# A change to a kernel

A Trainium2 kernel in raw Bass. Each change is traced through the code before it is run; then its result is given, and at the end why.

## The inputs

From the reference program:

~~~python
D_MODEL = 2048
BATCH = 1
SEQ = 512
DEPTH = 1
CTX_LEN = 256
GRID_W = 64
D_MIX = D_MODEL
D_GDN = D_MIX // 2
D_RWKV = D_MIX - D_GDN
GDN_HEAD = 128
GDN_HEADS = D_GDN // GDN_HEAD
RWKV_HEAD = 64
RWKV_HEADS = D_RWKV // RWKV_HEAD
CONV_K = 5
CHUNK = 64
LORA_W = 96
LORA_A = 96
EPS = 1e-6
GN_EPS = 64e-5
GDN_COLS = 4 * D_GDN + 4 * GDN_HEADS
RWKV_SHIFT_COLS = 3 * D_RWKV + 2 * LORA_W + 2 * LORA_A
RWKV_COLS = RWKV_SHIFT_COLS + D_RWKV
IN_COLS = GDN_COLS + RWKV_COLS
_first_inputs = first_inputs
_narrow_inputs = first_inputs
D_MIX_2 = D_MODEL
HEAD_DIM = 64
D_ATTN = D_MIX_2 // 2
D_CONV = D_MIX_2 - D_ATTN
N_Q_HEADS = D_ATTN // HEAD_DIM
N_KV_HEADS = 4
GQA_GROUP = N_Q_HEADS // N_KV_HEADS
D_KV = N_KV_HEADS * HEAD_DIM
WINDOW = 128
BLOCK = 128
CONV_WIDTH = 31
CONV_GROUPS = D_CONV // HEAD_DIM
N_BUCKETS = 32
MAX_DISTANCE = 128
LN_EPS = 1e-5
ALPHA = (2.0 * DEPTH) ** 0.25
BETA = (8.0 * DEPTH) ** -0.25
D_IN = sum(SPLIT_SIZES)
_first_inputs_2 = second_inputs
def setup_inputs(seed=0):
    out = dict(first_inputs(seed))
    for name, value in second_inputs(seed + 1).items():
        if name != "x":
            out[name + "_2"] = value
    return out
def setup_inputs(seed=0):
    import zlib
    import numpy as np
    out = dict(_drawn_inputs(seed))
    spreads = {}
    factors = {'sinks_2': 2.88, 'conv_b_2': 8.0}
    for name, (base, spread) in spreads.items():
        noise = np.random.default_rng([zlib.crc32(name.encode()), seed]).standard_normal(out[name].shape)
        drawn = base * np.exp(spread * noise) if base else spread * noise
        out[name] = jnp.asarray(drawn.astype(out[name].dtype))
    for name, factor in factors.items():
        out[name] = (out[name] * factor).astype(out[name].dtype)
    return out
~~~

## The kernel

This version passes the check below. Parts that the changes do not touch are left out, as marked.

~~~python
import math
from contextlib import ExitStack
import concourse.bass as bass
from concourse import mybir
F32 = mybir.dt.float32
F32R = mybir.dt.float32r
ALU = mybir.AluOpType
ACT = mybir.ActivationFunctionType
AX_X = mybir.AxisListType.X
P = 128
D = 2048
KT = D // P
LAT, CTX = 512, 256
TOK = LAT + CTX
GH = 8
# ... lines 16 to 18 left out
GT = TOK + 4
GC = LAT + 4
UN = 6
EXPM = 0.6065306597126334
GS_N = 2 * TOK + 3 * LAT + 12
RING = 4
HK = KT // 2
# ... lines 26 to 37 left out
def program(nc, io, out):
    ctx = ExitStack()
    with ctx:
        def sb(name, shape, dtype=F32, scope=ctx):
            return scope.enter_context(nc.sbuf_tensor(name, shape, dtype))
        def pb(name, shape):
            return ctx.enter_context(nc.psum_tensor(name, shape, F32))
        def sem(name):
            return ctx.enter_context(nc.semaphore(name))
# ... lines 47 to 51 left out
        RP = sb("RP", [P, PAIRS, R_NPAR])
# ... lines 53 to 57 left out
        first, work = ctx.enter_context(ExitStack()), ctx.enter_context(ExitStack())
        hT = mixers.enter_context(nc.sbuf_tensor("hT", [P, KT, TOK], F32, side="right"))
        ring = sb("ring", [P, RING, HK, P], scope=first)
# ... lines 61 to 65 left out
        pj = [pjl, tp8[:, 0, 0:4].rearrange("p a b -> p (a b)"), pjc]
        C = io["cst_at"]
        ident = cst[:, C["ident"]:C["ident"] + P]
        ones = cst[:, C["ones"]:C["ones"] + P]
# ... lines 70 to 77 left out
        def pr(name, n=1, k=0):
            return par[:, Q[name] + k:Q[name] + k + n]
        gate_rows = nc.dram_tensor("gate_rows", [3, 2, GH, GT], F32, kind="Internal").ap()
# ... lines 81 to 83 left out
        ydram = nc.dram_tensor("ydram", [16, P, LAT], F32, kind="Internal").ap()
# ... lines 85 to 100 left out
        S = {}
# ... lines 102 to 104 left out
        ga_d = nc.dram_tensor("ga_d", [GH, P, 3 * TOK + LAT], F32, kind="Internal").ap()
        gv_d = nc.dram_tensor("gv_d", [GH, P, TOK], F32, kind="Internal").ap()
        gs_d = nc.dram_tensor("gs_d", [GH, P, GS_N], F32, kind="Internal").ap()
        nr_d = nc.dram_tensor("nr_d", [GH, 10, P], F32, kind="Internal").ap()
# ... lines 109 to 135 left out
                env["ring"] = sb("ring_o", [P, RING, HK, P])
# ... lines 137 to 139 left out
                env["bias"] = sb("bias", [P, KT, 256])
# ... lines 141 to 147 left out
def phase_mod(nc, e):
    io, hT, par, cst, gate, mod2, carve, pr = (e[k] for k in ("io", "hT", "par", "cst", "gate", "mod2", "carve", "pr"))
    S, pj, xu, tp8, ones, ident, rows = (e[k] for k in ("S", "pj", "xu", "tp8", "ones", "ident", "rows"))
# ... lines 151 to 154 left out
    sq = carve(2, TOK)
    sums = carve(TOK)
    rstd = carve(TOK)
# ... lines 158 to 161 left out
    eps = carve(1)
# ... lines 163 to 168 left out
    with nc.Block() as block:
# ... lines 170 to 189 left out
        def _(act):
# ... lines 191 to 204 left out
            for k in range(SHARED):
                act.activation(hT[:, k, 0:LAT], hT[:, k, 0:LAT], ACT.Identity, bias=mod[:, k, 0:1],
                               scale=scl[:, k, 0:1]).then_inc(S["a_h"], 1)
# ... lines 208 to 245 left out
            dve.tensor_copy(cs_kept, cs[:]).then_inc(S["a_cs"], 1)
# ... lines 247 to 251 left out
                        dve.tensor_tensor(sums[:], sums[:], sq[:, k % 2], ALU.add).then_inc(S["a_add"], 1)
                    else:
                        dve.wait_ge(e["w_used"], RING)
                        dve.tensor_copy(sums[:], sq[:, 0]).then_inc(S["a_add"], 1)
# ... lines 256 to 260 left out
                    dve.tensor_tensor(hT[:, k], hT[:, k], rstd[:], ALU.mult).then_inc(S["a_xn"], 1)
# ... lines 262 to 264 left out
                    dve.tensor_copy(modr[0:3, b], xu[b][0:3, :]).then_inc(S["a_row"], 1)
                dve.wait_ge(S["a_turn"], i * 2 + 2)
                dve.tensor_copy(modc[:, i * 8:i * 8 + 8].rearrange("p (b n) s -> p b n s", b=2), turned[:, :, :, 0:3]).then_inc(S["a_mc"], 1)
# ... lines 268 to 285 left out
def phase_gates(nc, e):
    io, hT, carve, S, pj, rows = (e[k] for k in ("io", "hT", "carve", "S", "pj", "rows"))
# ... lines 288 to 307 left out
    with nc.Block() as block:
# ... lines 309 to 356 left out
        def _(dve):
            n = [0]
            def link(ins):
                n[0] += 1
                ins.then_inc(S["b_v"], 1)
                dve.wait_ge(S["b_v"], n[0])
# ... lines 363 to 383 left out
            for d in range(2):
                first = 15 if d else 0
# ... lines 386 to 428 left out
def delta_core(nc, e, free):
    io, S, xu, tp, pjl, pjc, ident, ones, lmask, incl, pr = (
        e[k] for k in ("io", "S", "xu", "tp", "pjl", "pjc", "ident", "ones", "lmask", "incl", "pr"))
    gc, gate_rows, ydram, ga_d, gv_d, gs_d = (e[k] for k in ("gc", "gate_rows", "ydram", "ga_d", "gv_d", "gs_d"))
# ... lines 433 to 436 left out
    def carver(name):
        at, view = [0], free[name]
# ... lines 439 to 446 left out
    soon, carve, last = carver("soon"), carver("then"), carver("last")
    A = soon(3 * TOK + LAT)
# ... lines 449 to 459 left out
    KL = [carve(2, UN, P) for _ in range(2)]
# ... lines 461 to 463 left out
    oT, sq, nr, ybuf = last(LAT), last(LAT), last(LAT), last(LAT)
    eps = carve(1)
    KBG = [g[:, 0:2 * TOK].rearrange("p (d t) -> p d t", d=2) for g in GS]
    QG = [g[:, 2 * TOK:2 * TOK + 2 * LAT].rearrange("p (d t) -> p d t", d=2) for g in GS]
# ... lines 468 to 697 left out
    def delta_vector(dve):
        n_ = [0]
        def link(ins):
            n_[0] += 1
            ins.then_inc(S["g_v"], 1)
            dve.wait_ge(S["g_v"], n_[0])
# ... lines 704 to 738 left out
        def invert(b, n):
# ... lines 740 to 758 left out
            elif n in (G_VALUES, G_KEYS):
                w = n - G_VALUES
                dve.wait_ge(S["g_vk"], 2 * b + w + 1)
                for d in range(2):
                    dst, c = (KL[b % 2][:, d], tail[b % 3][:, d]) if w else (bV[b % 2][:, d], gc[:, b, 2 + d])
# ... lines 764 to 837 left out
def stream(sp, e, src, half, tiles, start=0):
    ring, w_loaded, w_used = e["ring"], e["w_loaded"], e["w_used"]
# ... lines 840 to 844 left out
DONE = 2
def split_weights(pool, e, done, loaded, first, halves_n):
    S, ring, w_loaded, w_used = (e[k] for k in ("S", "ring", "w_loaded", "w_used"))
# ... lines 848 to 859 left out
    S, high, low, w_used = (e[k] for k in ("S", "high", "low", "w_used"))
# ... lines 861 to 878 left out
R_SPREAD, R_BT, R_NEXT, R_LC, R_CT, R_MB, R_MC, R_TURNED, R_DONE = 0, 0, 1, 2, 4, 6, 9, 5, 12
# ... lines 880 to 889 left out
    for d, dst in enumerate((LBr[0:48], LB[64:112])):
# ... lines 891 to 935 left out
def half_tile(pe, e, lat, ctxp, s, hf):
    high, low, wh, wl = (e[k] for k in ("high", "low", "wh", "wl"))
    for k in range(HK):
        kk = hf * HK + k
        for n, (w, a) in enumerate(((wh, high), (wh, low), (wl, high))):
            first, final = kk == 0 and n == 0, kk == KT - 1 and n == 2
# ... lines 942 to 946 left out
    S = e["S"]
# ... lines 948 to 952 left out
    S = e["S"]
# ... lines 954 to 969 left out
def phase_proj(nc, e):
    io, carve, S, pj, xu, tp8, blk, istk, rst, RP, pr = (
# ... lines 972 to 983 left out
    sq, nr = cs, gn
# ... lines 985 to 991 left out
    raw = carve(3, GT + 4)
    zraw = carve(LAT)
# ... lines 994 to 996 left out
    KB, EG, KBG = carve(2, GT), carve(2, GT), carve(2, GT)
    QG = carve(2, LAT)
    gsg, gz = KBG[:, 0], QG[:, 0]
# ... lines 1000 to 1002 left out
    eps = carve(1)
    gate_rows, nr_d, ga_d, gv_d, gs_d, ones, ident = (
# ... lines 1005 to 1019 left out
    with nc.Block() as block:
# ... lines 1021 to 1025 left out
        def _(sp):
# ... lines 1027 to 1084 left out
            def both(dst, src, sem):
                sp.dma_start(dst[:, ..., 0:LAT], src[:, ..., 0:LAT]).then_inc(S[sem], 16)
                sp.dma_start(dst[:, ..., LAT:TOK], src[:, ..., GC:GT]).then_inc(S[sem], 16)
            def store_head(h):
                both(ga_d[h, :, 0:TOK], qkv[:, 1], "q_st")
                both(ga_d[h, :, TOK:3 * TOK].rearrange("p (d t) -> p d t", d=2), KB, "q_st")
                both(gs_d[h, :, 0:2 * TOK].rearrange("p (d t) -> p d t", d=2), KBG, "q_st")
                sp.dma_start(ga_d[h, :, 3 * TOK:3 * TOK + LAT], qkv[:, 0, 0:LAT]).then_inc(S["q_st"], 16)
                sp.dma_start(gs_d[h, :, 2 * TOK:2 * TOK + 2 * LAT].rearrange("p (d t) -> p d t", d=2), QG).then_inc(S["q_st"], 16)
                sp.dma_start(gs_d[h, :, GS_N - 12:GS_N].rearrange("p (d u) -> p d u", d=2), egl).then_inc(S["q_st"], 16)
# ... lines 1095 to 1098 left out
            def norms_of(h):
# ... lines 1100 to 1102 left out
                for dst, c0, c1 in ((sqq, 0, 4), (sqk[:, 0:LAT], 4, 8), (sqk[:, GC:GT], 8, 10)):
                    sp.dma_start(dst, nr_d[h, c0:c1].rearrange("c t -> (c t)").partition_broadcast(P)).then_inc(S["q_nl"], 16)
            def head(h):
# ... lines 1106 to 1117 stand in the diff
                    rows_of(h + 1)
                    if after:
                        halves_of(t + 4, 0, 3)
# ... lines 1121 to 1127 left out
            with sp.Fori(0, PAIRS - 1) as i:
# ... lines 1129 to 1134 left out
            sp.wait_ge(S["q_zs"], 16 * GH)
        @block.tensor
        def _(pe):
            def tile(t, j, ctx, which=(0, 1)):
                b = j % 2
                for hf in which:
# ... lines 1141 to 1152 left out
            def head_norms(h):
                pe.wait_ge(S["q_sq"], 2 * h + 2)
                for c in range(4):
                    pe.matmul(col[:, c:c + 1], sqq[:, c * P:c * P + P], ones[:, 0:1], start=True, stop=True)
# ... lines 1157 to 1219 left out
        def _(act):
# ... lines 1221 to 1230 left out
            def scaled(h, j):
                src, dst = raws[j], mixed[j]
# ... lines 1233 to 1275 left out
            def head_square(h, j):
                m = GT if j else LAT
                act.wait_ge(S["q_silu"], 3 * h + j + 1)
                act.activation((sqk if j else sqq)[:, 0:m], qkv[:, j, 0:m], ACT.Square).then_inc(S["q_sq"], 1)
            def next_head(h, t, n, between):
                weights(n + 4)
                if h:
                    act.wait_ge(S["q_zz"], h)
# ... lines 1284 to 1310 left out
                act.activation(ncol, col, ACT.Sqrt, bias=eps[:]).then_inc(S["q_nc"], 1)
                head_sigmoid(h, 2)
                act.wait_ge(S["q_tr"], h + 1)
                act.activation(rowsb[0:10], nrT[0:10], ACT.Copy).then_inc(S["q_rw"], 1)
# ... lines 1315 to 1321 stand in the diff
                if i:
                    act.wait_ge(S["p_x"], i * 2)
                act.activation(nr[:, 0:LAT], ctxs[0][:, 0:LAT], ACT.Sqrt, bias=eps[:]).then_inc(S["p_rt"], 1)
                act.activation(nr[:, LAT:TOK], ctxs[1][:, 0:CTX], ACT.Sqrt, bias=eps[:]).then_inc(S["p_rt"], 1)
# ... lines 1326 to 1407 left out
        def _(dve):
            n = [0]
            def link(ins):
                n[0] += 1
                ins.then_inc(S["p_v"], 1)
                dve.wait_ge(S["p_v"], n[0])
# ... lines 1414 to 1455 left out
            def head_conv(h, j):
                m = GT if j else LAT
                dve.wait_ge(S["q_ps"], 3 * h + j + 1)
                for o in range(1, CONVK):
                    ins = dve.scalar_tensor_tensor(qkv[:, j, 0:m], raw[:, j, o:o + m], hp(h, 5 * j + o), qkv[:, j, 0:m], ALU.mult, ALU.add)
# ... lines 1461 to 1464 left out
            def head_silu(h, j):
                m = GT if j else LAT
                dve.wait_ge(S["q_sig"], 4 * h + j + 1)
                dve.tensor_tensor(qkv[:, j, 0:m], qkv[:, j, 0:m], gsg[:, 0:m], ALU.mult).then_inc(S["q_silu"], 1)
            def next_head(h, m):
# ... lines 1470 to 1478 left out
                head_conv(h, 2)
                dve.wait_ge(S["q_nc"], h + 1)
# ... lines 1481 to 1490 stand in the diff
                if more:
                    weights(m + 2)
# ... lines 1493 to 1496 left out
                dve.wait_ge(S["q_rows"], 64 * (h + 1))
                for d in range(2):
# ... lines 1499 to 1511 stand in the diff
                    next_head(h + 1, m)
            def period(i):
                m = 16 + 8 * i
                dve.wait_ge(S["p_rt"], i * 2 + 2)
                link(dve.reciprocal(nr, nr))
# ... lines 1517 to 1521 left out
                if i == PAIRS - 1:
                    dve.wait_ge(S["p_lo"], 2 * PAIRS)
                    dve.memset(raw[:], 0.0).then_inc(S["q_v0"], 1)
# ... lines 1525 to 1548 left out
            dve.memset(eps[:], 1e-6).then_inc(S["p_v0"], 1)
# ... lines 1550 to 1587 left out
def phase_rwkv(nc, e):
    io, carve, S, pj, xu, tp8, istk, RP = (
# ... lines 1590 to 1592 left out
    NL = [r_lat(0), r_lat(1)]
    unit = 2 * UN * P
    KA, BX, CX = ([carve(2, UN, 64) for _ in range(2)] for _ in range(3))
# ... lines 1596 to 1600 left out
    KX, V, BT, CT, LC, TT = ([carve(2, UN, 64) for _ in range(2)] for _ in range(6))
    RX, MB, MC = ([carve(2, NL[hh], 64) for hh in range(2)] for _ in range(3))
# ... lines 1603 to 1618 left out
    mean, rstd = carve(8), carve(8)
    eps = carve(1)
# ... lines 1621 to 1629 left out
    outs = [b[:, 0:LAT].rearrange("p (c t) -> p c t", t=64) for b in (pj[2], pj[0])]
# ... lines 1631 to 1633 left out
    SET = 64
# ... lines 1635 to 1649 left out
    def set_there(eng, a):
        if a:
            eng.wait_ge(S["r_lp"], a * SET)
        else:
            eng.wait_ge(S["r_ls"], SET)
# ... lines 1655 to 1657 left out
        return m // 2 * 13 + m % 2 * 6 + j + 1
    with nc.Block() as block:
        @block.gpsimd
# ... lines 1661 to 1666 stand in the diff
                pool.dma_start(late[:, x % LATE], io["w_ada"][8 + x // 16, :, x % 16]).then_inc(S[f"r_lw{x % LATE}"], 16)
        @block.sync
        def _(sp):
            def load_a(a, of=(0, 1, 2)):
                for q in of:
                    dst = (KA, BX, CX)[q][a % 2]
                    sp.dma_start(dst[:].rearrange("p d u t -> p (d u t)"),
                                 rk_d[a // 2, a % 2, q].rearrange("p d u t -> p (d u t)")).then_inc(S[("r_la", "r_lc")[a % 2]], 16)
# ... lines 1675 to 1678 left out
            def blocks_there(a):
                sp.wait_ge(S["r_pa"], a * 2 + 2)
                blocks_out(sp, e, S, "r", a, LT[a % 2], range(4))
                blocks_in(sp, e, S, "r", a, LBr, LB)
            def blocks_back(a):
                inverse_out(sp, e, S, "r", a, ZBr, ZB)
# ... lines 1685 to 1692 stand in the diff
                if a + 1 < 2 * PAIRS:
                    sp.wait_ge(S["r_q"], a * 6)
                    load_a(a + 1)
# ... lines 1696 to 1701 left out
        def _(pe):
            delta_start, delta_rest = delta_tensor(pe)
            def done(last, sem):
                for ins in last:
                    ins.then_inc(S[sem], 1)
            def products(a):
# ... lines 1708 to 1714 stand in the diff
                    done(last, "r_p")
            def group(a, name):
                hh, o = a % 2, bank(a, name)
                if name == "BT":
# ... lines 1719 to 1724 stand in the diff
                elif name == "MB":
                    pe.wait_ge(S["r_pe"], a * 2 + 2)
                    set_there(pe, a)
# ... lines 1728 to 1834 left out
            def pair(i, more, first=False):
                def fill0(n):
                    prepare(i * 2 + 1, n)
                    if n == OUT_AT and not first:
                        heads_out(i - 1)
                def fill1(n):
                    if more:
# ... lines 1842 to 1852 left out
            pair(PAIRS - 1, False)
            delta_rest(lambda: heads_out(PAIRS - 1))
# ... lines 1855 to 1863 stand in the diff
                    act.wait_ge(S["r_p"], a * 8 + 2 * d if a else 2 * d + 2)
                    act.activation(LT[a % 2][:, d], o[:, d], ACT.Copy).then_inc(S["r_pa"], 1)
                act.wait_ge(S["r_pa"], a * 2 + 2)
                blocks_out(act, e, S, "r", a, LT[a % 2], range(4, 8))
            def prepare(a, n):
                if n in (R_BT, R_CT):
                    dst, name = (BT, "BT") if n == R_BT else (CT, "CT")
                    act.wait_ge(S["r_p"], a * 8 + (6 if n == R_BT else 12 if a + 1 < 2 * PAIRS else 8))
                    act.activation(dst[a % 2][:], bank(a, name), ACT.Copy).then_inc(S["r_pe"], 1)
                if n in R_TURN:
                    l = R_TURN.index(n)
                    o, b = bank(a, f"turn{l}"), 8 << l
                    for d in range(2):
                        act.wait_ge(S["r_tr"], a * 2 * NT + l * 4 + 2 * d + 2)
                        t, s = (halves(TT[a % 2][:, d], b, 1 - d), halves(o[:, d], b, 1 - d)) if l else (T[:, d], o[:, d])
                        act.activation(t, s, ACT.Copy).then_inc(S["r_tt"], 1)
                if n == R_NEXT and a + 1 < 2 * PAIRS:
                    products(a + 1)
            def scan(i, hh, fill):
                m = i * 2 + hh
                for j in range(UN):
# ... lines 1885 to 1887 left out
                    act.activation(W[:], W_, ACT.Copy, scale=-1.0).then_inc(S["r_wc"], 1)
# ... lines 1889 to 1892 left out
            def heads_out(i, n):
                if n == 0:
                    act.wait_ge(S["r_oc"], i + 1)
                    act.activation(osq[:].rearrange("p c t -> p (c t)"), Oc[:].rearrange("p c t -> p (c t)"), ACT.Square).then_inc(S["r_sq"], 1)
                elif n == 1:
                    act.wait_ge(S["r_vr"], i + 1)
                    act.activation(rstd[:], rstd[:], ACT.Sqrt, bias=eps[:], scale=1.0 / 64).then_inc(S["r_sd"], 1)
# ... lines 1900 to 1926 left out
        def _(dve):
            delta_start, delta_rest = delta_vector(dve)
            n_ = [0]
            def link(ins):
                n_[0] += 1
                ins.then_inc(S["r_v"], 1)
                dve.wait_ge(S["r_v"], n_[0])
# ... lines 1934 to 1937 left out
            def group(a, name, n):
                hh, o = a % 2, bank(a, name)
                dve.wait_ge(S["r_q"], a * 6 + 2 * n + 2)
                dst, mask, nu = {"LC": (LC, strict64, UN), "MB": (MB, incl64, NL[hh]), "MC": (MC, incl64, NL[hh])}[name]
# ... lines 1942 to 1975 left out
            def later(m, n):
                which = 0 if m < 4 else 2
# ... lines 1978 to 2053 left out
def phase_out(nc, e):
    io, carve, S, pj, gate, mod2, pr, ones = (e[k] for k in ("io", "carve", "S", "pj", "gate", "mod2", "pr", "ones"))
# ... lines 2056 to 2058 left out
    X = carve(KT, LAT)
    whole = carve(KT, LAT)
    sq = carve(2, LAT)
    rstd = carve(LAT)
# ... lines 2063 to 2065 left out
    eps = carve(1)
    half = io["base_o"]
    banks = [pj[0][:, 0:LAT], e["xu"][0][:, 0:LAT]]
    kv_banks = banks + [e["xu"][1][:, 0:LAT], pj[2][:, 0:LAT]]
    ring, w_loaded = e["ring"], e["w_loaded"]
# ... lines 2071 to 2177 left out
EARLY = 4
def phase_two(nc, e):
    io, ring, carve, S, pj, xu, tp8, pr, ones, ident, mod2, out = (
        e[k] for k in ("io", "ring", "carve", "S", "pj", "xu", "tp8", "pr", "ones", "ident", "mod2", "out"))
    w_loaded, w_used = e["w_loaded"], e["w_used"]
    high, low, bias = e["high"], e["low"], e["bias"]
    x_at = e["at"][0]
    Y = carve(8, LAT)
    uc = carve(8, LAT)
    X = e["arena"][:, x_at:x_at + KT * LAT].rearrange("p (k t) -> p k t", k=KT)
# ... lines 2188 to 2203 left out
    gcv = bias[:].rearrange("p a b -> p (a b)").rearrange("p (k t) -> p k t", t=LAT)
    sq = carve(2, LAT)
    mean, rstd = carve(LAT), carve(LAT)
    graw = carve(2, LAT)
# ... lines 2208 to 2210 left out
    eps = carve(1)
    yc = carve(LAT)
    xsum = carve(LAT)
    half = io["base_2"]
    wb = loads(half)
    A = 0
    BODY = 16
    half_g = half + A + 4 * BODY
    half_p = half_g + 16 + EARLY
    banks = [pj[0][:, 0:LAT], xu[0][:, 0:LAT]]
    half_o = half_p - EARLY
    early = [tp8[:, t // 2].rearrange("p (h a) b -> p h (a b)", h=2)[:, t % 2] for t in range(EARLY)]
# ... lines 2223 to 2225 left out
    with nc.Block() as block:
# ... lines 2227 to 2270 left out
        def _(pe):
            P0 = pj[0][:, 0:LAT]
# ... lines 2273 to 2277 left out
            for i in range(4):
# ... lines 2279 to 2283 left out
                    column_tile(pe, e, "n_done", P0, half + A + i * BODY + 2 * t + 1)
# ... lines 2285 to 2301 left out
                def values(h):
# ... lines 2303 to 2306 left out
                    for n in range(4):
                        o = pj[2][hs, n * P:n * P + P]
# ... lines 2309 to 2334 left out
                values(3)
            pe.wait_ge(S["n_ev"], 1 + 32)
            for t in range(8):
# ... lines 2338 to 2343 stand in the diff
                    c, kk = slice(k * P, k * P + P), hf * HK + k
                    if n < EARLY:
                        pe.wait_ge(S["n_ysl"], kk + 1)
                    pe.matmul(lat, e["parts"][0][:, n % 2, c], high[:, kk], start=kk == 0, stop=False)
# ... lines 2348 to 2372 stand in the diff
            pe.wait_ge(S["n_ysl"], KT)
            for n in range(EARLY):
                half_column(early[n], 1, EARLY + n, KT - 1)
            with pe.Fori(2, KT // 2) as i:
                for t in range(2):
                    pe.wait_ge(S["z_r"], 1 + i * 2 + t)
                    column_tile(pe, e, "n_done", banks[t], half_o + i * RING + 2 * t + 1)
            pe.wait_ge(S["z_xs"], KT)
            pe.matmul(pj[2][:, 0:LAT], ones, xsum[:], start=True, stop=True).then_inc(S["z_s"], 1)
            for k in range(KT):
                pe.wait_ge(S["z_sq"], 8 + k + 1)
                last = pe.matmul(pj[2][:, 0:LAT], ones, sq[:, k % 2], start=k == 0, stop=k == KT - 1)
                last.then_inc(S["z_ss"], 1)
        @block.scalar
        def _(act):
            P0 = pj[0][:, 0:LAT]
            for n in range(2):
                act.wait_ge(w_loaded[n], loads(half) + 16)
                act.activation(e["parts"][0][:, n], ring[:, n].rearrange("p k c -> p (k c)"), ACT.Copy).then_inc(S["n_hi"], 1)
            for j in range(2):
                for g in (2 * j, 2 * j + 1):
                    a = 64 * (g % 2)
                    last = act.activation(kT[a:a + 64, g], (P0, xu[0][:, 0:LAT])[j][a:a + 64], ACT.Copy)
                last.then_inc(S["n_kv"], 1)
            for j in range(2):
                act.activation(qs[:, j], (xu[1][:, 0:LAT], pj[2][:, 0:LAT])[j], ACT.Copy).then_inc(S["n_kv"], 1)
            act.wait_ge(S["n_vt"], 1)
            for j in range(2):
                act.activation(V[:, :, j * P:j * P + P], tp8[:, j, 0:4], ACT.Copy).then_inc(S["n_kv"], 1)
            act.wait_ge(S["n_dup"], 64)
            act.wait_ge(S["n_kv"], 6)
            def rounded(n):
                act.wait_ge(w_loaded[n % RING], loads(half) + 16 + n // RING * 16)
                if n >= 2:
                    act.wait_ge(S["n_done"], DONE + n - 1)
                act.activation(e["parts"][0][:, n % 2], ring[:, n % RING].rearrange("p k c -> p (k c)"), ACT.Copy).then_inc(S["n_hi"], 1)
            def ahead(t, which):
                if 2 * t + 2 + which < 4 * BODY:
                    rounded(2 * t + 2 + which)
            for i in range(4):
# ... lines 2413 to 2444 left out
                act.wait_ge(S["n_done"], hw + 6)
                if i:
                    act.wait_ge(S["n_u"], i * 2)
                act.activation(ab[:], P0, ACT.Copy).then_inc(S["n_ev"], 1)
# ... lines 2449 to 2452 left out
                act.wait_ge(S["n_done"], hw + 8)
                act.activation(sb_[:], P0, ACT.Sigmoid).then_inc(S["n_ev"], 1)
# ... lines 2455 to 2457 left out
                act.wait_ge(S["n_done"], hw + 10)
                act.wait_ge(S["n_u"], i * 2 + 1)
                act.activation(ab[:], P0, ACT.Copy).then_inc(S["n_ev"], 1)
# ... lines 2461 to 2464 left out
                act.wait_ge(S["n_done"], hw + 12)
                act.activation(sb_[:], P0, ACT.Sigmoid).then_inc(S["n_ev"], 1)
# ... lines 2467 to 2470 left out
                act.wait_ge(S["n_done"], hw + 14)
                act.wait_ge(S["n_y"], 1 + i * 2)
                act.activation(ga[:], P0, ACT.Copy)
                act.activation(gs[:], P0, ACT.Sigmoid).then_inc(S["n_ev"], 1)
# ... lines 2475 to 2477 left out
                act.wait_ge(S["n_done"], hw + 16)
                act.wait_ge(S["n_y"], 1 + i * 2 + 1)
                act.activation(ga[:], P0, ACT.Copy)
# ... lines 2481 to 2504 stand in the diff
                    act.wait_ge(S["z_u"], k - 1)
                act.activation(sa_[:, k % 2], uc[:, k], ACT.Sigmoid, bias=pr("cln", 16)[:, 8 + k:9 + k], scale=pr("cln", 16)[:, k:k + 1])
                act.activation(uc[:, k], uc[:, k], ACT.Identity, bias=pr("cln", 16)[:, 8 + k:9 + k], scale=pr("cln", 16)[:, k:k + 1]).then_inc(S["z_i"], 1)
            with act.Fori(0, 2) as i:
                for t in range(4):
                    y8 = bass.ds(i * 4 + t + 8, 1)
                    act.wait_ge(S["z_y"], 1 + i * 4 + t + 1)
                    act.activation(high[:, y8].rearrange("p a t -> p (a t)"), yc[:], ACT.Copy).then_inc(S["n_ysh"], 1)
# ... lines 2513 to 2519 stand in the diff
        @block.vector
        def _(dve):
# ... lines 2522 to 2527 left out
            def link(ins):
                n[0] += 1
                ins.then_inc(S["n_v"], 1)
                dve.wait_ge(S["n_v"], n[0])
            def rows(i, h):
# ... lines 2533 to 2535 left out
                b = bias[:, i * 4 + h:i * 4 + h + 1]
# ... lines 2537 to 2542 left out
            def norm(i, h):
                dve.wait_ge(S["n_x"], i * 4 + h + 1)
                link(dve.tensor_tensor(sm[:], sm[:], es[:], ALU.add))
                link(dve.reciprocal(rd[:], sm[:]))
                dve.tensor_tensor(sc[:], sc[:], rd.unsqueeze(2).to_broadcast([P, 4, 256]), ALU.mult).then_inc(S["n_p"], 1)
            def unit(u):
                dve.wait_ge(S["n_ev"], 1 + u // 2 * 8 + 4 + 2 * (u % 2))
                if u >= 2:
                    dve.wait_ge(S["n_cv"], 1 + u - 1)
                dve.tensor_tensor(ub[u % 2][:, 30:], ab[:], sb_[:], ALU.mult).then_inc(S["n_u"], 1)
            def conv(u, a, b):
                w, x = cw[:, u], ub[u % 2]
                for o in range(a, b):
                    if o == 0:
                        dve.wait_ge(S["n_u"], u + 1)
                        if u:
                            dve.wait_ge(S["n_cv"], 1 + u)
                        link(dve.tensor_scalar(ca[:], x[:, 0:LAT], w[:, 0:1], w[:, 31:32], ALU.mult, ALU.add))
                    elif o < 30:
                        link(dve.scalar_tensor_tensor(ca[:], x[:, o:o + LAT], w[:, o:o + 1], ca[:], ALU.mult, ALU.add))
                    else:
                        dve.scalar_tensor_tensor(uc[:, u], x[:, o:o + LAT], w[:, o:o + 1], ca[:], ALU.mult, ALU.add).then_inc(S["n_cv"], 1)
            def gate(i, j):
# ... lines 2566 to 2568 left out
                dve.tensor_tensor(Y[:, i * 2 + j], at_[:, j], ga[:], ALU.mult).then_inc(S["n_y"], 1)
            for i in range(4):
                u = 2 * i
                def before(a, b):
                    if i:
                        conv(u - 1, a, b)
# ... lines 2575 to 2587 left out
                conv(u, 0, 9)
                rows(i, 2)
                conv(u, 9, 11)
                norm(i, 2)
                conv(u, 11, 13)
                rows(i, 3)
                conv(u, 13, 15)
                norm(i, 3)
                unit(u + 1)
                conv(u, 15, 20)
                gate(i, 0)
                conv(u, 20, 31)
            conv(7, 0, 4)
            gate(3, 1)
            dve.memset(eps[:], 1e-5).then_inc(S["n_v0"], 1)
# ... lines 2603 to 2636 stand in the diff
            with dve.Fori(0, 2) as i:
                for t in range(4):
# ... lines 2639 to 2645 stand in the diff
                                      ALU.subtract).then_inc(S["n_ysl"], 1)
                    dve.wait_ge(S["n_ysl"], 8 + i * 4 + t + 1)
            dve.wait_ge(S["n_xs"], 16)
            for t in range(EARLY):
                dve.wait_ge(S["n_done"], DONE + A + 4 * BODY + 16 + EARLY + t + 1)
                dve.scalar_tensor_tensor(X[:, t], early[t], mod2[:, 32 + t:33 + t], X[:, t], ALU.mult, ALU.add).then_inc(S["z_r"], 1)
                dve.wait_ge(S["z_r"], 2 + t + 1)
                if t:
                    dve.wait_ge(S["z_xs"], t)
                    dve.tensor_tensor(xsum[:], xsum[:], X[:, t], ALU.add).then_inc(S["z_xs"], 1)
                else:
                    dve.tensor_copy(xsum[:], X[:, 0]).then_inc(S["z_xs"], 1)
            with dve.Fori(2, KT // 2) as i:
                for t in range(2):
                    dve.wait_ge(S["n_done"], DONE + A + 4 * BODY + 16 + i * RING + 2 * t + 2)
                    x = X[:, bass.ds(i * 2 + t, 1)].rearrange("p a t -> p (a t)")
                    dve.scalar_tensor_tensor(x, banks[t], mod2[:, bass.ds(i * 2 + t + 32, 1)], x, ALU.mult, ALU.add).then_inc(S["z_r"], 1)
                    dve.wait_ge(S["z_r"], 2 + i * 2 + t + 1)
# ... lines 2664 to 2673 stand in the diff
p_bs p_bv p_bz p_cs p_done p_ev p_ex p_hi p_ka p_kr p_lo p_lw p_mix p_mv p_out p_pre p_rk p_rt p_sg p_split p_sq p_ss p_th p_v p_v0 p_vc p_vs p_vt p_vx p_w0 p_w1 p_x p_zs r_b16 r_ds r_la r_lc r_lb r_ls r_lp r_m r_o r_oc r_p r_pa r_pe r_q r_s r_sa r_sac r_sd r_sq r_st r_t r_tr r_tt r_u r_v r_v0 r_vr r_w r_wc r_x r_xs r_y r_yt r_yx r_z r_zero r_zs r_lu r_lw0 r_lw1 r_lw2 r_lw3 r_h1 r_h2 r_h3 r_h4 r_fl r_fb r_zm r_pd
o_y0 o_y1 o_y2 o_y3 o_y4 o_y5 o_y6 o_y7 o_w o_x o_xx o_r o_ss o_sq o_v o_rt o_n o_h o_b o_bd o_bm o_done o_doneh o_yh o_yl o_hh o_hl
n_done n_doneh n_hi n_vt n_ysh n_ysl n_xa n_xs n_pw n_kv n_dup n_ev n_at n_sc n_p n_tr n_pt n_pv n_y n_ks n_cv n_m n_x n_u n_v0 n_v
z_g z_gm z_xs z_s z_sq z_ss z_u z_y z_r z_c z_rt z_n z_i z_m z_rr z_o z_st""".split()
def constants():
# ... lines 2679 to 2688 left out
    add("ones", np.ones((P, P)))
# ... lines 2690 to 2727 left out
    base = np.concatenate([r[:, None] // 16 == np.arange(8)[None], tt // 16 == np.arange(4)[None], m64, lm64.reshape(P, -1)],
# ... lines 2729 to 2832 left out
~~~

## The check

Each version is built for the chip and then run in the instruction-level simulator with its race detector on. The run must end, and the outputs must be finite and agree with the reference within bounds. A version can fail by a data race, a semaphore race, a deadlock, NaN or inf, wrong values, a read of memory that it has not written, or a refusal by the build. The simulator fills memory that was never written with NaN and refuses most reads of bytes that still belong to an earlier tile.

## Change 1, to the kernel above

~~~diff
--- before.py
+++ after.py
@@ -1106,12 +1106,15 @@
                 t, more, after = 40 + 4 * h, h < GH - 1, h < GH - 2
                 sp.wait_ge(S["q_silu"], 3 * h + 3)
                 both(gv_d[h], qkv[:, 2], "q_vs")
-                sp.wait_ge(S["q_zz"], h + 1)
-                sp.dma_start(gs_d[h, :, GS_N - 12 - LAT:GS_N - 12], gz).then_inc(S["q_zs"], 16)
                 if more:
+                    sp.wait_ge(S["q_zz"], h + 1)
+                    sp.dma_start(gs_d[h, :, GS_N - 12 - LAT:GS_N - 12], gz).then_inc(S["q_zs"], 16)
                     halves_of(t, 4, 6)
                 sp.wait_ge(S["q_pre"], h + 1)
                 store_head(h)
+                if not more:
+                    sp.wait_ge(S["q_zz"], h + 1)
+                    sp.dma_start(gs_d[h, :, GS_N - 12 - LAT:GS_N - 12], zraw).then_inc(S["q_zs"], 16)
                 if more:
                     halves_of(t, 6, 8)
                     sp.wait_ge(S["q_st"], 9 * 16 * (h + 1))
@@ -1315,7 +1318,7 @@
                 weights(n + 9)
                 head_raw(t + 3, 3)
                 act.wait_ge(S["q_silu"], 3 * h + 3)
-                act.activation(gsg[:, 0:LAT], zraw, ACT.Sigmoid).then_inc(S["q_sig"], 1)
+                act.activation(gsg[:, 0:LAT] if h < GH - 1 else raw[:, 0, 0:LAT], zraw, ACT.Sigmoid).then_inc(S["q_sig"], 1)
             def period(i):
                 n, t = 16 + 8 * i, 8 + 4 * i
                 act.wait_ge(S["p_ss"], i + 1)
@@ -1481,10 +1484,11 @@
                 dve.reciprocal(ncol, ncol).then_inc(S["q_rc"], 1)
                 head_silu(h, 2)
                 weights(m + 9)
-                dve.wait_ge(S["q_sig"], 4 * h + 4)
-                if h:
-                    dve.wait_ge(S["q_zs"], 16 * h)
-                dve.tensor_tensor(gz, zraw, gsg[:, 0:LAT], ALU.mult).then_inc(S["q_zz"], 1)
+                if h < GH - 1:
+                    dve.wait_ge(S["q_sig"], 4 * h + 4)
+                    if h:
+                        dve.wait_ge(S["q_zs"], 16 * h)
+                    dve.tensor_tensor(gz, zraw, gsg[:, 0:LAT], ALU.mult).then_inc(S["q_zz"], 1)
             def head(h):
                 m = 16 + 8 * (PAIRS + h)
                 more = h < GH - 1
@@ -1499,13 +1503,16 @@
                     link(dve.tensor_tensor(KB[:, d], KB[:, d], qkv[:, 1], ALU.mult))
                 for d in range(2):
                     dve.tensor_tensor(KBG[:, d], KB[:, d], EG[:, d], ALU.mult)
-                dve.wait_ge(S["q_zs"], 16 * (h + 1))
+                dve.wait_ge(S["q_zs"], 16 * (h + 1 if more else h))
                 for d in range(2):
                     end = 0 if d else P - 1
                     dve.tensor_tensor(QG[:, d], qkv[:, 0, 0:LAT], EG[:, d, 0:LAT], ALU.mult)
                     dve.tensor_copy(egl[:, d, 0:4], EG[:, d, end:LAT:P])
                     last = dve.tensor_copy(egl[:, d, 4:6], EG[:, d, GC + end:GT:P])
                 last.then_inc(S["q_pre"], 1)
+                if not more:
+                    dve.wait_ge(S["q_sig"], 4 * h + 4)
+                    dve.tensor_tensor(zraw, zraw, raw[:, 0, 0:LAT], ALU.mult).then_inc(S["q_zz"], 1)
                 if more:
                     weights(m + 4)
                     weights(m + 5)
@@ -1661,6 +1668,7 @@
         def _(pool):
             for n, name in enumerate(("r_y", "r_st")):
                 pool.memset(unused[:, n:n + 1], 0.0).then_inc(S[name], 1)
+            pool.wait_ge(S["r_ls"], SET)
             for x in range(256):
                 if x >= LATE:
                     pool.wait_ge(S["r_lu"], x - LATE + 1)
@@ -1685,8 +1693,8 @@
                 inverse_in(sp, e, S, "r", a, Z)
             load_a(0, (0, 1))
             sp.dma_start(bmask, io["base16"]).then_inc(S["r_b16"], 16)
+            blocks_there(0)
             load_a(1)
-            blocks_there(0)
             blocks_back(0)
             for a in range(1, 2 * PAIRS):
                 blocks_there(a)
@@ -1708,7 +1716,7 @@
                 o = bank(a - 1, "next")
                 if a:
                     pe.wait_ge(S["r_pe"], a * 2 - 1)
-                pe.wait_ge(S[("r_la", "r_lc")[a % 2]], a // 2 * 48 + 48)
+                pe.wait_ge(S[("r_la", "r_lc")[a % 2]], a // 2 * 48 + (48 if a else 32))
                 for d in range(2):
                     for u in range(UN):
                         last = [pe.matmul(o[hs, d, u], BX[a % 2][hs, d, u], KA[a % 2][hs, d, u], start=True, stop=True) for hs in HEADS]
@@ -1719,6 +1727,8 @@
                     if a:
                         pe.wait_ge(S["r_t"], a * NT)
                 elif name == "LC":
+                    if a == 0:
+                        pe.wait_ge(S["r_la"], 48)
                     pe.wait_ge(S["r_tt"], a * NT + 2)
                 elif name == "CT":
                     pe.wait_ge(S["r_pd"], a * 3 + 1)
@@ -1855,9 +1865,10 @@
         @block.scalar
         def _(act):
             delta_start, delta_rest = delta_scalar(act)
+            act.wait_ge(S["r_v0"], 2)
+            act.wait_ge(S["r_la"], 32)
             act.dma_start(CX[0][:].rearrange("p d u t -> p (d u t)"), rk_d[0, 0, 2].rearrange("p d u t -> p (d u t)")).then_inc(S["r_la"], 16)
             load_set(act, 0, S["r_ls"])
-            act.wait_ge(S["r_v0"], 2)
             def products(a):
                 o = bank(a - 1, "next")
                 for d in range(2):
@@ -2338,6 +2349,9 @@
                 if t >= 2:
                     pe.wait_ge(S["z_g"], t)
                 column_tile(pe, e, "n_done", banks[t % 2], half_g + 2 * t + 1)
+                if t == 6:
+                    pe.wait_ge(S["z_us"], 1)
+                    pe.matmul(pj[2][:, 0:LAT], ones, xsum[:], start=True, stop=True).then_inc(S["z_s"], 1)
             def half_column(lat, hf, n, last_k):
                 pe.wait_ge(w_used, half_o + n + 1)
                 for k in range(HK):
@@ -2348,25 +2362,19 @@
                     pe.matmul(lat, e["parts"][0][:, n % 2, c], low[:, kk], start=False, stop=False)
                     last = pe.matmul(lat, e["parts"][1][:, n % 2, c], high[:, kk], start=False, stop=kk == last_k)
                 last.then_inc(S["n_done"], 1)
-            for k in range(8):
-                pe.wait_ge(S["n_cv"], 1 + k + 1)
-                last = pe.matmul(pj[2][:, 0:LAT], ones, uc[:, k], start=k == 0, stop=k == 7)
-            last.then_inc(S["z_s"], 1)
-            half_column(early[0], 0, 0, -1)
-            for k in range(8):
-                pe.wait_ge(S["z_sq"], k + 1)
-                last = pe.matmul(pj[2][:, 0:LAT], ones, sq[:, k % 2], start=k == 0, stop=k == 7)
-                last.then_inc(S["z_ss"], 1)
-            for n in range(1, EARLY):
+            for n in range(EARLY):
                 half_column(early[n], 0, n, -1)
+                if n == 0:
+                    pe.wait_ge(S["z_a"], 8)
+                    pe.matmul(pj[2][:, 0:LAT], ones, xsum[:], start=True, stop=True).then_inc(S["z_ss"], 1)
             pe.wait_ge(S["z_g"], 1 + 8)
             for t in range(8):
-                pe.wait_ge(S["z_y"], 1 + t)
+                pe.wait_ge(S["z_y"], t if t else 1)
                 pe.wait_ge(w_loaded[t % 4], loads(half_p) + (t // 4 + 1) * 16)
                 for k in range(8):
                     if t == 0:
                         pe.wait_ge(S["z_u"], k + 1)
-                    last = pe.matmul(P0, ring[:, t % 4, k], uc[:, k], start=k == 0, stop=k == 7)
+                    last = pe.matmul(banks[t % 2], ring[:, t % 4, k], uc[:, k], start=k == 0, stop=k == 7)
                 last.then_inc(S["n_pw"], 1)
             pe.wait_ge(S["z_y"], 1 + 8)
             pe.wait_ge(S["n_y"], 1 + 8)
@@ -2481,24 +2489,28 @@
                 act.activation(gs[:], P0, ACT.Sigmoid).then_inc(S["n_ev"], 1)
                 ahead(T + 7, 1)
                 heads(1)
-            with act.Fori(0, 4) as i:
-                for t in range(2):
-                    act.wait_ge(S["n_done"], DONE + A + 4 * BODY + i * RING + 2 * t + 2)
-                    act.wait_ge(S["z_gm"], 1 + i * 2 + t)
-                    act.activation(graw[:, 0], banks[t], ACT.Copy)
-                    act.activation(graw[:, 1], banks[t], ACT.Sigmoid).then_inc(S["z_g"], 1)
-            def norm_squares(n, view, base):
-                for k in range(n):
-                    act.wait_ge(S["z_c"], base + k + 1)
-                    if base + k >= 2:
-                        act.wait_ge(S["z_ss"], base + k - 1)
-                    act.activation(sq[:, k % 2], view[:, k], ACT.Square).then_inc(S["z_sq"], 1)
-                act.wait_ge(S["z_ss"], base + n)
-                act.activation(rstd[:], pj[2][:, 0:LAT], ACT.Sqrt, bias=eps[:], scale=1.0 / (n * P)).then_inc(S["z_rt"], 1)
+            def raw(t):
+                act.wait_ge(S["n_done"], DONE + A + 4 * BODY + 2 * t + 2)
+                act.wait_ge(S["z_gm"], 1 + t)
+                act.activation(graw[:, 0], banks[t % 2], ACT.Copy)
+                act.activation(graw[:, 1], banks[t % 2], ACT.Sigmoid).then_inc(S["z_g"], 1)
+            def square(k, view, base):
+                if base + k >= 2:
+                    act.wait_ge(S["z_a"], base + k - 1)
+                act.activation(sq[:, k % 2], view[:, k], ACT.Square).then_inc(S["z_sq"], 1)
+            for t in range(6):
+                raw(t)
+            for k in range(8):
+                act.wait_ge(S["z_c"], k + 1)
+                square(k, uc, 0)
+            raw(6)
             act.wait_ge(S["n_y"], 1 + 8)
+            act.wait_ge(S["n_done"], DONE + A + 4 * BODY + 16)
             for k in range(8):
                 act.activation(high[:, k], Y[:, k], ACT.Copy).then_inc(S["n_ysh"], 1)
-            norm_squares(8, uc, 0)
+            raw(7)
+            act.wait_ge(S["z_ss"], 1)
+            act.activation(rstd[:], pj[2][:, 0:LAT], ACT.Sqrt, bias=eps[:], scale=1.0 / (8 * P)).then_inc(S["z_rt"], 1)
             for k in range(8):
                 act.wait_ge(S["z_n"], k + 1)
                 if k >= 2:
@@ -2513,7 +2525,13 @@
             act.wait_ge(S["n_xa"], 32)
             for k in range(KT):
                 act.activation(X[:, k], X[:, k], ACT.Copy, scale=ALPHA).then_inc(S["n_xs"], 1)
-            norm_squares(KT, X, 8)
+            for k in range(KT):
+                act.wait_ge(S["z_c"], 8 + k + 1)
+                if k >= 2:
+                    act.wait_ge(S["z_ss"], 1 + k - 1)
+                act.activation(sq[:, k % 2], X[:, k], ACT.Square).then_inc(S["z_sq"], 1)
+            act.wait_ge(S["z_ss"], 1 + KT)
+            act.activation(rstd[:], pj[2][:, 0:LAT], ACT.Sqrt, bias=eps[:], scale=1.0 / D).then_inc(S["z_rt"], 1)
             for k in range(KT):
                 act.wait_ge(S["z_n"], 8 + k + 1)
                 act.activation(X[:, k], X[:, k], ACT.Identity, bias=pr("ln2", 32)[:, 16 + k:17 + k], scale=pr("ln2", 32)[:, k:k + 1]).then_inc(S["z_o"], 1)
@@ -2603,34 +2621,46 @@
             def product(k):
                 dve.wait_ge(S["z_g"], 1 + k + 1)
                 dve.tensor_tensor(gcv[:, k], graw[:, 0], graw[:, 1], ALU.mult).then_inc(S["z_gm"], 1)
+            def squares_sum(k, dst, base, first):
+                dve.wait_ge(S["z_sq"], base + k + 1)
+                if k == first:
+                    dve.tensor_copy(dst, sq[:, k % 2]).then_inc(S["z_a"], 1)
+                else:
+                    dve.wait_ge(S["z_a"], base + k)
+                    dve.tensor_tensor(dst, dst, sq[:, k % 2], ALU.add).then_inc(S["z_a"], 1)
             product(0)
-            conv(7, 4, 9)
+            conv(7, 4, 12)
             product(1)
-            conv(7, 9, 14)
+            conv(7, 12, 20)
             product(2)
-            conv(7, 14, 20)
+            conv(7, 20, 28)
             product(3)
-            conv(7, 20, 31)
-            for k in range(4, 8):
-                product(k)
+            conv(7, 28, 31)
             dve.wait_ge(S["n_cv"], 1 + 8)
-            dve.wait_ge(S["n_y"], 1 + 8)
-            def norm_rows(n, view, base, which):
-                dve.wait_ge(S["z_s"], which)
-                dve.tensor_scalar(mean[:], pj[2][:, 0:LAT], 1.0 / (n * P), None, ALU.mult).then_inc(S["z_m"], 1)
-                dve.wait_ge(S["z_m"], which)
-                for k in range(n):
-                    dve.tensor_tensor(view[:, k], view[:, k], mean[:], ALU.subtract).then_inc(S["z_c"], 1)
-                dve.wait_ge(S["z_rt"], which)
-                dve.reciprocal(rstd[:], rstd[:]).then_inc(S["z_rr"], 1)
-                dve.wait_ge(S["z_rr"], which)
-                dve.wait_ge(S["z_c"], base + n)
-                for k in range(n):
-                    dve.tensor_tensor(view[:, k], view[:, k], rstd[:], ALU.mult).then_inc(S["z_n"], 1)
+            link(dve.tensor_tensor(xsum[:], uc[:, 0], uc[:, 1], ALU.add))
+            for k in range(2, 7):
+                link(dve.tensor_tensor(xsum[:], xsum[:], uc[:, k], ALU.add))
+            dve.tensor_tensor(xsum[:], xsum[:], uc[:, 7], ALU.add).then_inc(S["z_us"], 1)
+            product(4)
+            dve.wait_ge(S["z_s"], 1)
+            dve.tensor_scalar(mean[:], pj[2][:, 0:LAT], 1.0 / (8 * P), None, ALU.mult).then_inc(S["z_m"], 1)
+            dve.wait_ge(S["z_m"], 1)
+            for k in range(8):
+                dve.tensor_tensor(uc[:, k], uc[:, k], mean[:], ALU.subtract).then_inc(S["z_c"], 1)
+            product(5)
+            for k in range(8):
+                squares_sum(k, xsum[:], 0, 0)
+            product(6)
             for k in range(8):
                 dve.wait_ge(S["n_ysh"], k + 1)
                 dve.tensor_tensor(low[:, k], Y[:, k], high[:, k].bitcast(F32), ALU.subtract).then_inc(S["n_ysl"], 1)
-            norm_rows(8, uc, 0, 1)
+            product(7)
+            dve.wait_ge(S["z_rt"], 1)
+            dve.reciprocal(rstd[:], rstd[:]).then_inc(S["z_rr"], 1)
+            dve.wait_ge(S["z_rr"], 1)
+            dve.wait_ge(S["z_c"], 8)
+            for k in range(8):
+                dve.tensor_tensor(uc[:, k], uc[:, k], rstd[:], ALU.mult).then_inc(S["z_n"], 1)
             for k in range(8):
                 dve.wait_ge(S["z_i"], k + 1)
                 dve.tensor_tensor(uc[:, k], uc[:, k], sa_[:, k % 2], ALU.mult).then_inc(S["z_u"], 1)
@@ -2639,7 +2669,7 @@
                     k = bass.ds(i * 4 + t, 1)
                     y8 = bass.ds(i * 4 + t + 8, 1)
                     dve.wait_ge(S["n_pw"], 1 + i * RING + t + 1)
-                    dve.scalar_tensor_tensor(yc[:], pj[0][:, 0:LAT], pr("b_pw", 8)[:, k], gcv[:, k].rearrange("p a t -> p (a t)"),
+                    dve.scalar_tensor_tensor(yc[:], banks[t % 2], pr("b_pw", 8)[:, k], gcv[:, k].rearrange("p a t -> p (a t)"),
                                              ALU.add, ALU.mult).then_inc(S["z_y"], 1)
                     dve.wait_ge(S["n_ysh"], 8 + i * 4 + t + 1)
                     dve.tensor_tensor(low[:, y8].rearrange("p a t -> p (a t)"), yc[:], high[:, y8].rearrange("p a t -> p (a t)").bitcast(F32),
@@ -2664,10 +2694,20 @@
                     dve.wait_ge(S["z_xs"], i * 2 + t)
                     dve.tensor_tensor(xsum[:], xsum[:], x, ALU.add).then_inc(S["z_xs"], 1)
             dve.wait_ge(S["z_r"], 2 + KT)
-            norm_rows(KT, X, 8, 2)
+            dve.wait_ge(S["z_s"], 2)
+            dve.tensor_scalar(mean[:], pj[2][:, 0:LAT], 1.0 / D, None, ALU.mult).then_inc(S["z_m"], 1)
+            dve.wait_ge(S["z_m"], 2)
+            for k in range(KT):
+                dve.tensor_tensor(X[:, k], X[:, k], mean[:], ALU.subtract).then_inc(S["z_c"], 1)
+            dve.wait_ge(S["z_rt"], 2)
+            dve.reciprocal(rstd[:], rstd[:]).then_inc(S["z_rr"], 1)
+            dve.wait_ge(S["z_rr"], 2)
+            dve.wait_ge(S["z_c"], 8 + KT)
+            for k in range(KT):
+                dve.tensor_tensor(X[:, k], X[:, k], rstd[:], ALU.mult).then_inc(S["z_n"], 1)
 PHASES = [(phase_mod, "a"), (phase_gates, "b"), (phase_proj, "pq"), (phase_rwkv, "rg"),
           (phase_out, "o"), (phase_two, "nz")]
-SEMS = """a_par a_cst a_rows a_zero a_add a_x a_sig a_sq a_ss a_eps a_rt a_scl a_xn a_h a_hc a_cs a_mc a_d a_used a_row a_turn a_w0 a_w1 a_w2 a_w3 a_w4 a_w5 a_w6 a_w7
+SEMS = """z_us z_a a_par a_cst a_rows a_zero a_add a_x a_sig a_sq a_ss a_eps a_rt a_scl a_xn a_h a_hc a_cs a_mc a_d a_used a_row a_turn a_w0 a_w1 a_w2 a_w3 a_w4 a_w5 a_w6 a_w7
 b_h b_l b_z b_w b_out b_scan b_x b_p b_tr b_ea b_y b_v b_gc b_ex b_eg
 g_b16 g_d g_ds g_e g_la g_lc g_lg g_lt g_ltc g_lv g_m g_mt g_mtc g_o g_oo g_rt g_s g_sa g_sac g_sh g_md g_sq g_ss g_st g_t g_tr g_tt g_u g_v g_v0 g_vk g_vkc g_w g_wc g_x g_xs g_y g_z g_h1 g_h2 g_h3 g_h4 g_fl g_fb g_zm
 q_conv q_nc q_nl q_ns q_pre q_ps q_rc q_rows q_rw q_sig q_silu q_sq q_ss q_st q_v0 q_vs q_zs q_zz q_tr
~~~

### Trace

1. Inventory, in diff order.
- proj SP: for h=7, the gate store moves after `store_head` and reads `zraw`.
- proj ACT: for h=7, the sigmoid lands in `raw[:, 0, 0:LAT]`.
- proj DVE: the `gz` product is limited to h<7, the `q_zs` wait at h=7 falls from 128 to 112, and the `zraw` product comes last.
- rwkv: Pool waits `r_ls`. SP does `blocks_there(0)` before `load_a(1)`. PE waits `r_la` 32, then 48 at LC. ACT waits `r_v0` and `r_la` 32 before its loads.
- phase_two PE: one sum matmul at t==6, one squares matmul after `half_column` 0, pointwise output in alternating `banks`.
- phase_two ACT and DVE: the gate, norm and high/low work is interleaved, with `xsum` as adder. New semaphores are `z_us` and `z_a`, and `z_ss` is rebased from 8 to 1.

2. proj, h=7: does the sigmoid overwrite `raw[:, 0]` while a conv reads it? ACT waits `q_silu` ≥ 24, so all three silus of head 7 are done. Each silu follows its conv on DVE. No later head loads `raw`. Closed.

3. KBG[:,0] is `gsg`. At h=7 DVE writes KBG without having waited `q_sig` 32. The fourth sigmoid no longer targets `gsg`, and the third was awaited by `head_silu(7, 2)` with `q_sig` ≥ 31. No ACT write of `gsg` is outstanding.

4. QG[:,0] is `gz`. At h=7 DVE waits `q_zs` 112, which is seven stores for h=0..6, all from `gz`. The eighth store reads `zraw`. The earlier QG store of head 6 is covered: `q_rows` ≥ 512 needs `rows_of(7)`, which SP issues after `q_st` ≥ 9*16*7.

5. The `zraw` product waits `q_sig` ≥ 32, so ACT has finished reading `zraw` and writing `raw`. It raises `q_zz` to 8. SP waits 8 after `store_head(7)`, whose `q_pre` precedes the product on DVE, so there is no cycle. ACT in `next_head(7)` wants `q_zz` ≥ 7, given by the h=6 product. SP ends with `q_zs` ≥ 128. DRAM range and length (LAT) are unchanged.

6. rwkv, `r_la`: SP issues KA and BX (+32). ACT issues CX (+16) only after seeing 32. Could PE's wait for 32 be met by CX's partial increments? The Trainium skill warns that transfers sharing a semaphore can fill each other's count. Here the third cannot start before 32, so 32 means exactly KA and BX. `products(0)` reads only BX and KA.

7. LC at a=0 waits 48, so CX has landed. The operand lines of BT, issued earlier, are left out, and its only wait, on `r_t`, stands under `if a:`. Its name and its `BT` destination suggest BX, but that is not printed. `load_a(2)` comes after SP's `r_q` ≥ 6, so it cannot fill the 48 early, given that group 0 raises `r_q`.

8. Cycle test: `blocks_there(0)` waits `r_pa` 2, from ACT's copies after `r_p`, from PE after `r_la` 32, from SP's first two loads. None needs `load_a(1)`. ACT's `r_v0` wait was already there, only later, and its producer is left out. Pool waits `r_ls` 64, the same value as `set_there`, fed by `load_set(act, 0, ...)`. Pool's two memset increments precede it. No ring of waits appears in the printed lines.

9. phase_two gates. The bases of `z_g`, `z_gm`, `n_cv` and `z_y` are 1, as their waits show.
- raw(0) needs `z_gm` 1, raw(5) needs 6 (product 4), raw(7) needs 8 (product 6).
- product(k) needs `z_g` k+2.
- PE tile t waits `z_g` t, meaning raw(t-2). Tile 6 needs raw(4), which needs product(3), and that comes before `z_us` on DVE.
- Does DVE's `z_s` wait block tile 6? Product(3) is already done, so raw(4) and tile 6 proceed, then the matmul raises `z_s`. No deadlock.

10. conv(7) pieces are 0-4, 4-12, 12-20, 20-28, 28-31: every tap once. `n_cv` ≥ 9 precedes the `xsum` chain, where each add but the last is linked. Sum is uc[0]+uc[1], then 2..6, then 7: eight tiles. The scale 1/(8P) matches a ones matmul.

11. PSUM bank pj[2]: its attention reader lines are partly left out. ACT's `heads(1)` precedes raw(0), and gate(3,1) precedes `z_us` on DVE, so ACT's reads are behind. DVE reads the mean after `z_s` 1. PE rewrites pj[2] after `z_a` 8, which follows that read. ACT reads after `z_ss` 1.

12. Squares. square(k) waits `z_a` ≥ k-1: k=2 wants 1 (slot 0 consumed), k=7 wants 6 (index 5 consumed). `squares_sum(k)` waits `z_sq` k+1 and `z_a` k. The k=0 copy overwrites `xsum` after `z_s` 1, so PE has read it. product(5) needs raw(5), which ACT runs before the squares.

13. high/low reuse. ACT now writes `high` before raw(7). Is tile 7 still reading `high`? The added `n_done` wait at DONE+A+4*BODY+16 covers tile 7's second half, and `half_column` cannot supply that count as it needs `n_ysl`. DVE's `low` follows `n_ysh`. product(6) is satisfied by raw(6), ahead of the high loop. raw(7) fills `z_g` 9 for product(7).

14. PE `half_column(early[0], 0, 0, -1)` waits `n_ysl` 1..8, then `z_a` 8, both before any DVE wait for `z_rt`. ACT waits `z_ss` 1 after raw(7), and DVE product(7) then `z_rt`. The chain is acyclic. The removed DVE `n_y` wait is replaced by `n_ysh`, which follows ACT's own `n_y` wait.

15. Pointwise: t=0 and t=1 wait `z_y` 1, both banks free after `z_g` 9. t=2 waits 2 (result 0 read), t=7 waits 7 (result 5 read, same bank 1). DVE's `i * 4 + t` has the parity of t. PE and DVE overlap only on separate tensors pj[0] and xu[0]. `z_y` 9 closes both before reuse.

16. Final norm: `z_ss` starts at 1. At k=2 ACT waits 2, one matmul done; at k=15 it waits 15, index 13 done. The end is 17. `z_c` goes from 8 to 24, `z_s` 2, `z_rt` 2, `z_m` 2. The first `sq` rewrite follows `z_a` 8 through `z_ss` 1. The `xsum` rewrite follows `z_rt` 1. Matched.

17. Space: no new buffer. The allocator of the two new semaphore names is left out, and their letter falls in the "nz" phase. SP and Pool waits of phase_two are left out too; a hidden `z_ss` count of 8 there would stall, but none is printed.

18. Weighing: no printed line breaks. The riskiest new access is the early overwrite of `high` around gate tile 7, closed by the `n_done` +16 wait. Next is PE's partial `r_la` wait, closed by ACT's wait for 32. A pass is the forecast, with residual risk in the unseen operands and waits.

Verdict before the run: it passes the check (chance of passing: 82 in 100).

### Result

The version passed the check. It also gave the right result on a Trainium2 chip.

## Why change 1 passed

A near version failed with a data race:

~~~text
RaceCondition: Single-core race (core 0)
WRITE(arena_p) without proper synchronization with prior op WRITE(arena_p) which is Activation instruction #578, but this WRITE is only synchronized with Activation instructions through #576.
Prior Instruction I-6343 : ACT Activation wait:S[q_silu]>=24 out=[dt.float32@arena_p_set+9760:[[14608, 128], [1, 512]]] in=[dt.float32@arena_p_set+2328:[[14608, 128], [1, 512]], 0, 1, 0] func=ActivationFunctionType.Sigmoid  update:S[q_sig]++1
[cut]
~~~

From that version to this one:

~~~diff
--- before.py
+++ after.py
@@ -1319,5 +1319,5 @@
                 head_raw(t + 3, 3)
                 act.wait_ge(S["q_silu"], 3 * h + 3)
-                act.activation(gsg[:, 0:LAT], zraw, ACT.Sigmoid).then_inc(S["q_sig"], 1)
+                act.activation(gsg[:, 0:LAT] if h < GH - 1 else raw[:, 0, 0:LAT], zraw, ACT.Sigmoid).then_inc(S["q_sig"], 1)
             def period(i):
                 n, t = 16 + 8 * i, 8 + 4 * i
@@ -1513,5 +1513,5 @@
                 if not more:
                     dve.wait_ge(S["q_sig"], 4 * h + 4)
-                    dve.tensor_tensor(zraw, zraw, gsg[:, 0:LAT], ALU.mult).then_inc(S["q_zz"], 1)
+                    dve.tensor_tensor(zraw, zraw, raw[:, 0, 0:LAT], ALU.mult).then_inc(S["q_zz"], 1)
                 if more:
                     weights(m + 4)
~~~

The place where this could most easily have broken is head 7's gate sigmoid. `gsg` is `KBG[:, 0]`. For h=7 the change removes DVE's `q_sig` ≥ 32 wait from before the product in `next_head`. DVE then writes `KBG[:, d]` having waited only for the third sigmoid, `q_sig` ≥ 31. The `q_sig` ≥ 32 wait returns only after `q_pre`.

The near version kept `gsg[:, 0:LAT]` as the output. Its message reports ACT's Sigmoid write, `wait:S[q_silu]>=24` and 512 wide, followed by another write to `arena_p` that is synchronized only through #576 and not #578. That Sigmoid is the h=7 one, since 3*7+3 = 24. The second write is likely DVE's `KBG[:, 0]` product, because the message names neither its engine nor its instruction.

Here the output is `raw[:, 0, 0:LAT]` for h=7. The `q_silu` ≥ 24 wait means that all three of head 7's silus are done, and with them the convolutions that read `raw`. DVE reads the new place only after `q_sig` ≥ 32. Before the change, that wait stood ahead of the KBG writes for every head.

The deciding rule comes from the message and the code: two engines' writes to the same bytes need a semaphore between them. The fault's effect on a chip was not run.

The trace in hindsight. The forecast was right. Step 3 decided it: it names `KBG[:, 0]` as `gsg`, notes the missing `q_sig` 32 wait, and closes the suspicion with the redirected output. Steps 2 and 5 close the new place, `raw[:, 0]`. Step 18 ranked the `high` overwrite as riskiest, while the near version broke at step 3's place. Step 7 guessed BT's operand from its name; steps 8, 11 and 17 leaned on left-out lines. The pass shows that those hidden waits and operands raised no fault in the check, and that the two new semaphores were accepted.

To carry over. When a wait is moved later past other work on the same engine, list every buffer written in between and check for aliases of what the other engine still writes. Here `gsg` was `KBG[:, 0]`, so the sigmoid's output had to move along with the wait.
